# A change to a kernel

A Trainium2 kernel in Tile for eight cores. Each change is traced through the code before it is run; then its result is given, and at the end why.

## The inputs

From the reference program:

~~~python
D_MODEL = 1024
BATCH = 1
SEQ = 1024
DEPTH = 1
HEAD_DIM = 64
N_ATTN_HEADS = 8
ATTN_WIDTH = N_ATTN_HEADS * HEAD_DIM
LRU_WIDTH = D_MODEL - ATTN_WIDTH
N_LRU_BLOCKS = 8
LRU_BLOCK = LRU_WIDTH // N_LRU_BLOCKS
MIX_WIDTH = ATTN_WIDTH + LRU_WIDTH
IN_WIDTH = 3 * ATTN_WIDTH + 2 * LRU_WIDTH
CONV_WIDTH = 4
LRU_C = 8.0
D_FF = 4 * D_MODEL
BLOCK_Q = 128
EPS = 1e-6
kernel_name = 'hymba_style_rglru_stickbreaking_block'
_drawn_inputs = setup_float32
def setup_float32(seed: int = 0) -> dict:
    key = jax.random.key(0)
    ks = jax.random.split(key, 17)
    f32 = jnp.float32
    nrm = lambda kk, shape, s: jax.random.normal(kk, shape, f32) * s
    a0 = jax.random.uniform(ks[10], (DEPTH, LRU_WIDTH), f32, minval=0.9, maxval=0.999)
    return {
        'x': jax.random.normal(ks[0], (BATCH, SEQ, D_MODEL), f32),
        'norm1_g': 1.0 + nrm(ks[1], (DEPTH, D_MODEL), 0.02),
        'w_in': nrm(ks[2], (DEPTH, D_MODEL, IN_WIDTH), D_MODEL ** -0.5),
        'conv_w': nrm(ks[3], (DEPTH, CONV_WIDTH, LRU_WIDTH), CONV_WIDTH ** -0.5),
        'conv_b': nrm(ks[4], (DEPTH, LRU_WIDTH), 0.01),
        'w_rg': nrm(ks[5], (DEPTH, N_LRU_BLOCKS, LRU_BLOCK, LRU_BLOCK), LRU_BLOCK ** -0.5),
        'b_rg': nrm(ks[6], (DEPTH, LRU_WIDTH), 0.01),
        'w_ig': nrm(ks[7], (DEPTH, N_LRU_BLOCKS, LRU_BLOCK, LRU_BLOCK), LRU_BLOCK ** -0.5),
        'b_ig': nrm(ks[8], (DEPTH, LRU_WIDTH), 0.01),
        'lru_lambda': jnp.log(a0) - jnp.log1p(-a0),
        'q_norm_g': 1.0 + nrm(ks[11], (DEPTH, HEAD_DIM), 0.02),
        'k_norm_g': 1.0 + nrm(ks[12], (DEPTH, HEAD_DIM), 0.02),
        'w_out': nrm(ks[13], (DEPTH, MIX_WIDTH, D_MODEL), MIX_WIDTH ** -0.5),
        'norm2_g': 1.0 + nrm(ks[14], (DEPTH, D_MODEL), 0.02),
        'w_up': nrm(ks[15], (DEPTH, D_MODEL, D_FF), D_MODEL ** -0.5),
        'w_down': nrm(ks[16], (DEPTH, D_FF, D_MODEL), D_FF ** -0.5),
    }
def setup_float32(seed=0):
    import zlib
    import numpy as np
    out = dict(_drawn_inputs(seed))
    spreads = {}
    factors = {'norm1_g': 4.154,
     'conv_b': 5.414,
     'b_rg': 33.672,
     'b_ig': 31.594,
     'q_norm_g': 8.0,
     'k_norm_g': 8.0,
     'norm2_g': 9.248}
    for name, (base, spread) in spreads.items():
        noise = np.random.default_rng([zlib.crc32(name.encode()), seed]).standard_normal(out[name].shape)
        drawn = base * np.exp(spread * noise) if base else spread * noise
        out[name] = __import__('jax').numpy.asarray(drawn.astype(out[name].dtype))
    for name, factor in factors.items():
        out[name] = (out[name] * factor).astype(out[name].dtype)
    return out
def setup_inputs():
    return {k: jnp.asarray(v).astype(jnp.bfloat16) for k, v in setup_float32(0).items()}
~~~

## The kernel

This version passes the check below.

~~~python
from contextlib import ExitStack
import concourse.bass as bass
import concourse.tile as tile
from concourse import mybir
F32 = mybir.dt.float32
BF16 = mybir.dt.bfloat16
ALU = mybir.AluOpType
ACT = mybir.ActivationFunctionType
AX = mybir.AxisListType
_N_CORES = 8
EPS = 1e-6
ALL = ("core_a", "core_b", "hbm")
def input_shard_spec():
    return {
        "conv_w": (None, None, ALL),
        "conv_b": (None, ALL),
        "b_rg": (None, ALL),
        "b_ig": (None, ALL),
        "lru_lambda": (None, ALL),
        "w_rg": (None, ALL, None, None),
        "w_ig": (None, ALL, None, None),
        "w_up": (None, None, "hbm"),
        "w_down": (None, "hbm", None),
    }
def rev(ap):
    a = [list(d) for d in ap.ap]
    step, num = a[-1]
    a[-1] = [-step, num]
    return bass.AP(tensor=ap.tensor, offset=ap.offset + step * (num - 1), ap=a)
def kernel(tc, ins, outs):
    nc = tc.nc
    out = outs[0][0]
    x = ins["x"][0]
    w_in = ins["w_in"][0]
    w_out = ins["w_out"][0]
    w_up = ins["w_up"][0]
    w_down = ins["w_down"][0]
    V, S, G, T, Y = nc.vector, nc.scalar, nc.gpsimd, nc.tensor, nc.sync
    with ExitStack() as es:
        cst = es.enter_context(tc.sbuf_pool(name="cst", bufs=1))
        l1 = es.enter_context(tc.sbuf_pool(name="l1", bufs=1))
        wk = es.enter_context(tc.sbuf_pool(name="wk", bufs=2))
        sm = es.enter_context(tc.sbuf_pool(name="sm", bufs=2))
        ps = es.enter_context(tc.psum_pool(name="ps", bufs=2))
        pid_y = Y.partition_id()
        es.enter_context(tc.manual_schedule())
        S.preload_act_table_set("sigmoid_and_others")
        hT = [cst.tile([128, 8, 8, 64], BF16, name=f"hT{c}") for c in range(2)]
        mixr = [cst.tile([128, 8, 128], BF16, name=f"mixr{c}") for c in range(2)]
        res = [[hT[c][:].rearrange("p r k t -> p r (k t)"), cst.tile([128, 8, 512], BF16, name=f"res{c}")[:]] for c in range(2)]
        shared = [t[:] for t in hT + mixr] + [res[0][1], res[1][1]]
        cc = es.enter_context(tc.collective(replica_groups=[list(range(8))], shared_outs=shared, sems=8))
        sems = list(cc.sems)
        wz = l1.tile([128, 512], BF16, tag="fin", name="wz")
        V.memset(wz[:], 0.0)
        ident = cst.tile([128, 128], BF16, name="ident")
        mask = cst.tile([128, 128], BF16, name="mask")
        G.memset(ident[:], 1.0)
        G.memset(mask[:], 0.0)
        G.affine_select(out=ident[:], in_=ident[:], pattern=[[-1, 128]], compare_op=ALU.is_equal, fill=0.0, base=0, channel_multiplier=1)
        G.affine_select(out=mask[:], in_=mask[:], pattern=[[-1, 128]], compare_op=ALU.is_gt, fill=-1e30, base=0, channel_multiplier=1)
        mhalf = cst.tile([128, 4], F32, name="mhalf")
        V.memset(mhalf[:], -0.5)
        lnb = cst.tile([128, 1], F32, name="lnb")
        V.memset(lnb[:], 1e-18)
        Ib = []
        for b in range(2):
            t = cst.tile([128, 1025], F32, name=f"I{b}")
            V.memset(t[:, 1024:1025], 1.0)
            Ib.append(t)
        X = [cst.tile([128, 259], BF16, name=f"X{c}") for c in range(2)]
        V.memset(X[0][64:128, 0:3], 0.0)
        wrg = cst.tile([128, 128], BF16, name="wrg")
        wig = cst.tile([128, 128], BF16, name="wig")
        V.memset(wrg[:], 0.0)
        V.memset(wig[:], 0.0)
        xown = l1.tile([128, 1024], BF16, tag="x2b", name="xown")
        for c in range(2):
            Y.dma_start(out=xown[c * 64:(c + 1) * 64, :], in_=x[bass.ds(pid_y * 64 + c * 512, 64), :])
        prow1 = cst.tile([8, 128], BF16, name="prow1")
        Y.dma_start(out=prow1[:], in_=ins["norm1_g"][0].rearrange("(r c) -> r c", c=128))
        win = cst.tile([128, 8, 5, 64], BF16, name="win")
        w_in_v = w_in.rearrange("(k p) c -> p k c", p=128)
        for j in (3, 4, 0, 1, 2):
            Y.dma_start(out=win[:, :, j, :], in_=w_in_v[:, :, bass.ds(pid_y * 64 + j * 512, 64)])
        def dup(ap):
            r = ap.shape[0]
            return ap.unsqueeze(1).to_broadcast([r, 2, 64])
        prow = cst.tile([18, 128], BF16, name="prow")
        def prd(a, b):
            return prow[a:b, :].rearrange("r (h c) -> r h c", h=2)
        for r, nm in ((12, "conv_b"), (13, "b_rg"), (14, "b_ig"), (15, "lru_lambda"), (16, "q_norm_g"), (17, "k_norm_g")):
            G.dma_start(out=prd(r, r + 1), in_=dup(ins[nm][:, :]))
        Y.dma_start(out=prd(8, 12), in_=dup(ins["conv_w"][0]))
        Y.dma_start(out=prow[0:8, :], in_=ins["norm2_g"][0].rearrange("(r c) -> r c", c=128))
        for t, nm in ((wrg, "w_rg"), (wig, "w_ig")):
            for h in range(2):
                Y.dma_start(out=t[h * 64:(h + 1) * 64, h * 64:(h + 1) * 64], in_=ins[nm][0, 0])
        def warm(n, nm):
            t = ps.tile([128, 512], F32, tag="z", name=nm)
            for _ in range(n):
                T.matmul(t[:], lhsT=wz[:, 0:128], rhs=wz[:], start=True, stop=True)
        warm(8, "warm0")
        ss = cst.tile([128, 4], F32, name="ss")
        jk = [sm.tile([128, 512], BF16, tag="sq", name=f"jk{b}") for b in range(2)]
        S.activation(jk[0][:], xown[:, 0:512], ACT.Square, accum_out=ss[:, 0:1])
        V.scalar_tensor_tensor(out=jk[1][:], in0=xown[:, 512:1024], scalar=1.0, in1=xown[:, 512:1024], op0=ALU.mult, op1=ALU.mult, accum_out=ss[:, 1:2])
        V.tensor_tensor(out=ss[:, 2:3], in0=ss[:, 0:1], in1=ss[:, 1:2], op=ALU.add)
        V.tensor_scalar(out=ss[:, 2:3], in0=ss[:, 2:3], scalar1=1.0 / 1024, scalar2=EPS, op0=ALU.mult, op1=ALU.add)
        G.tensor_tensor(out=ss[:, 3:4], in0=ss[:, 2:3], in1=mhalf[:, 0:1], op=ALU.pow)
        dg = cst.tile([128, 128], BF16, name="dg")
        V.tensor_scalar(out=dg[:], in0=ident[:], scalar1=ss[:, 3:4], scalar2=None, op0=ALU.mult)
        hown = l1.tile([128, 2, 8, 64], BF16, tag="h2", name="hown")
        hps = [ps.tile([128, 4, 2, 64], F32, tag="mm", bufs=3, name=f"hps{b}") for b in range(2)]
        for k in range(8):
            T.matmul(hps[k // 4][:, k % 4].rearrange("p c t -> p (c t)"), lhsT=xown[:, k * 128:(k + 1) * 128], rhs=dg[:], start=True, stop=True)
        pp1_ps = ps.tile([128, 8], BF16, tag="ms", bufs=1, name="pp1_ps")
        T.transpose(pp1_ps[:], prow1[:], ident[0:8, 0:8])
        warm(4, "warm1")
        pp_ps = ps.tile([128, 18], BF16, tag="ms", bufs=1, name="pp_ps")
        T.transpose(pp_ps[:], prow[:], ident[0:18, 0:18])
        warm(8, "warm2")
        for c in range(2):
            V.tensor_copy(out=hown[:, c, 0:4, :], in_=hps[0][:, :, c, :])
            S.copy(hown[:, c, 4:8, :], hps[1][:, :, c, :])
            inc = cc.remote_dma_broadcast_einops(hT[c][:].rearrange("p r k t -> p r (k t)"), hown[:, c].rearrange("p k t -> p (k t)"), remote_sem=sems[c], repeat="R p f -> S p R f")
            cc.wait_inc(sems[c], inc, acquire=[hT[c][:]])
        scr = cst.tile([1, 8], BF16, name="scr")
        xo = [cst.tile([128, 1024], BF16, name=f"xo{c}") for c in range(2)]
        wo = cst.tile([128, 8, 1024], BF16, name="wo")
        wu = cst.tile([128, 8, 2048], BF16, name="wu")
        wd = cst.tile([128, 16, 1024], BF16, name="wd")
        def load_wu(n):
            Y.dma_start(out=wu[:, :, n * 512:(n + 1) * 512], in_=w_up.rearrange("(k p) f -> p k f", p=128)[:, :, n * 512:(n + 1) * 512])
        def load_wd(hf, q):
            Y.dma_start(out=wd[:, 8 * q:8 * q + 8, hf * 512:(hf + 1) * 512], in_=w_down.rearrange("(m p) d -> p m d", p=128)[:, 8 * q:8 * q + 8, hf * 512:(hf + 1) * 512])
        def late_weights():
            Y.dma_start(out=scr[0:1, 1:2], in_=mixr[0][0:1, 0, 0:1])
            for n in range(1, 4):
                load_wu(n)
            for hf in range(2):
                for q in range(2):
                    load_wd(hf, q)
        pp1 = cst.tile([128, 8], F32, name="pp1")
        V.tensor_copy(out=pp1[:], in_=pp1_ps[:])
        for k in range(8):
            V.tensor_scalar(out=win[:, k], in0=win[:, k], scalar1=pp1[:, k:k + 1], scalar2=None, op0=ALU.mult)
        pp = cst.tile([128, 18], F32, name="pp")
        V.tensor_copy(out=pp[:], in_=pp_ps[:])
        gqk = cst.tile([128, 1], F32, name="gqk")
        bh = cst.tile([128, 2], F32, name="bh")
        dcv = cst.tile([128, 4, 128], BF16, name="dcv")
        sp2 = cst.tile([128, 1], F32, name="sp2")
        nsp4 = cst.tile([128, 1], F32, name="nsp4")
        def params():
            V.tensor_tensor(out=gqk[:], in0=pp[:, 16:17], in1=pp[:, 17:18], op=ALU.mult)
            V.tensor_scalar(out=bh[:], in0=pp[:, 13:15], scalar1=0.5, scalar2=None, op0=ALU.mult)
            for k in range(4):
                V.tensor_scalar(out=dcv[:, k, :], in0=ident[:], scalar1=pp[:, 8 + k:9 + k], scalar2=None, op0=ALU.mult)
            S.activation(sp2[:], pp[:, 15:16], ACT.Softplus, scale=-1.0)
            S.preload_act_table_set("sigmoid_and_others")
            V.tensor_scalar(out=sp2[:], in0=sp2[:], scalar1=2.0, scalar2=None, op0=ALU.mult)
            V.tensor_scalar(out=nsp4[:], in0=sp2[:], scalar1=-2.0, scalar2=None, op0=ALU.mult)
        vt = cst.tile([128, 8, 64], BF16, name="vt")
        qT = cst.tile([64, 1024], BF16, name="qT")
        kT = cst.tile([64, 1024], BF16, name="kT")
        mix = [cst.tile([128, 4, 2, 128], BF16, name=f"mix{c}") for c in range(2)]
        gls = [cst.tile([128, 256], BF16, name=f"gl{c}") for c in range(2)]
        carry = cst.tile([128, 4], F32, name="carry")
        live = {}
        def hr(c, *hs):
            for h in hs:
                t = wk.tile([128, 8, 4, 64], BF16, tag="hr", name=f"hr{c}{h}")
                V.tensor_copy(out=t[:], in_=hT[c][:, 4 * h:4 * h + 4].rearrange("p r k t -> p k r t"))
                live["hr", c, h] = t
        def xg_mm(c):
            xg = ps.tile([128, 512], F32, tag="mm", bufs=3, name=f"xg{c}")
            for k in range(8):
                T.matmul(xg[:], lhsT=win[:, k, 3:5, :].rearrange("p j c -> p (j c)"), rhs=hT[c][:, :, k, :], start=(k == 0), stop=(k == 7))
            live["xg", c] = xg
        def xg_ev(c):
            Xc, xg = X[c], live["xg", c]
            V.tensor_copy(out=Xc[0:64, 0:259], in_=xg[0:64, 253:512])
            if c == 0:
                V.tensor_copy(out=X[1][64:128, 0:3], in_=xg[0:64, 509:512])
        def xg_ev2(c):
            Xc, xg = X[c], live["xg", c]
            S.copy(Xc[64:128, 3:259], xg[0:64, 0:256])
            S.copy(gls[c][0:64, :], xg[64:128, 256:512])
            S.copy(gls[c][64:128, :], xg[64:128, 0:256])
        def qkv_mm(c, h):
            i = 4 * c + 2 * h
            t = live["hr", c, h]
            pj = ps.tile([128, 2, 256], F32, tag="mm", bufs=3, name=f"pj{i}")
            for a in range(2):
                for k in range(8):
                    T.matmul(pj[:, a, 0:192], lhsT=t[:, k, 2 * a:2 * a + 2, :].rearrange("p r t -> p (r t)"), rhs=win[:, k, 0:3, :].rearrange("p j c -> p (j c)"), start=(k == 0), stop=(k == 7))
            live["pj", c, h] = pj
        def qkv_sq(c, h):
            i = 4 * c + 2 * h
            pj = live["pj", c, h]
            sq = sm.tile([128, 2, 128], F32, tag="sq", name=f"sq{i}")
            S.activation(sq[:], pj[:, :, 0:128], ACT.Square)
            live["sq", c, h] = sq
        def qkv_v(c, h):
            i = 4 * c + 2 * h
            S.copy(vt[:, i:i + 2, :], live["pj", c, h][:, :, 128:192])
        def qkv_st(c, h):
            i = 4 * c + 2 * h
            st = sm.tile([128, 2, 4], F32, tag="st", name=f"st{i}")
            V.tensor_reduce(out=st[:, 0, :], in_=live["sq", c, h][:].rearrange("p a (j b) -> p (a j) b", j=2), axis=AX.X, op=ALU.add)
            V.tensor_scalar(out=st[:, 0, :], in0=st[:, 0, :], scalar1=64.0 * EPS, scalar2=None, op0=ALU.add)
            live["st", c, h] = st
        def qkv_pow(c, h):
            st = live["st", c, h]
            G.tensor_tensor(out=st[:, 1, :], in0=st[:, 0, :], in1=mhalf[:], op=ALU.pow)
        def qk_n(c, h):
            i = 4 * c + 2 * h
            pj, st = live["pj", c, h], live["st", c, h]
            qk = sm.tile([128, 2, 2, 64], BF16, tag="qk", name=f"qk{i}")
            V.tensor_tensor(out=qk[:], in0=pj[:, :, 0:128].rearrange("p a (j b) -> p a j b", j=2), in1=st[:, 1, :].rearrange("p (a j) -> p a j", a=2).unsqueeze(3).to_broadcast([128, 2, 2, 64]), op=ALU.mult)
            live["qk", c, h] = qk
        def qk_t(c, h):
            i = 4 * c + 2 * h
            qk = live["qk", c, h]
            qkT = ps.tile([128, 2, 128], BF16, tag="ms", bufs=1, name=f"qkT{i}")
            live["qkT", c, h] = qkT
            for a in range(2):
                T.transpose(qkT[:, a, :], qk[:, a].rearrange("p j b -> p (j b)"), ident[:])
            V.tensor_scalar(out=qT[:, i * 128:(i + 2) * 128], in0=qkT[0:64].rearrange("p a t -> p (a t)"), scalar1=gqk[0:64, :], scalar2=None, op0=ALU.mult)
        def k_ev(c, h):
            i = 4 * c + 2 * h
            qkT = live["qkT", c, h]
            S.copy(kT[:, i * 128:(i + 2) * 128], qkT[64:128].rearrange("p a t -> p (a t)"))
        def Z(i):
            n = (i + 1) * 128
            s = wk.tile([128, 1024], F32, tag="s", name=f"s{i}")
            for k0 in range(0, n, 512):
                m = min(512, n - k0)
                z = ps.tile([128, 512], F32, tag="z", name=f"z{i}_{k0}")
                last = k0 + m == n
                T.matmul(z[:, 0:m], lhsT=qT[:, i * 128:(i + 1) * 128], rhs=kT[:, k0:k0 + m], start=True, stop=not last)
                if last:
                    T.matmul(z[:, m - 128:m], lhsT=ident[:], rhs=mask[:], start=False, stop=True)
                live["z", i, k0] = z
            live["s", i] = s
        def SG(i):
            n = (i + 1) * 128
            for k0 in range(0, n, 512):
                m = min(512, n - k0)
                S.activation(live["s", i][:, k0:k0 + m], live["z", i, k0][:, 0:m], ACT.Sigmoid, scale=-8.0)
        def SC(i):
            n = (i + 1) * 128
            o = 1024 - n
            I = Ib[i % 2]
            sr = rev(live["s", i][:, 0:n])
            V.tensor_tensor_scan(out=rev(I[:, o:1024]), data0=sr, data1=sr, initial=1.0, op0=ALU.mult, op1=ALU.min)
            w = wk.tile([128, 1024], BF16, tag="w", name=f"w{i}")
            G.tensor_tensor(out=w[:, 0:n], in0=I[:, o + 1:1025], in1=I[:, o:1024], op=ALU.subtract)
            live["w", i] = w
        def W(i):
            w = live["w", i]
            tp = ps.tile([128, 8, 128], BF16, tag="tp", name=f"wtp{i}")
            for k in range(i + 1):
                T.transpose(tp[:, k, :], w[:, k * 128:(k + 1) * 128], ident[:])
            live["wtp", i] = tp
        def WE(i, eng=None):
            tp = live["wtp", i]
            wT = wk.tile([128, 8, 128], BF16, tag="wT", name=f"wT{i}")
            if eng is V:
                V.tensor_copy(out=wT[:, 0:i + 1], in_=tp[:, 0:i + 1])
            else:
                S.copy(wT[:, 0:i + 1], tp[:, 0:i + 1])
            live["wT", i] = wT
        def PV(i):
            c, wT = i // 4, live["wT", i]
            po = ps.tile([64, 128], F32, tag="ms", bufs=1, name=f"po{i}")
            for k in range(i + 1):
                T.matmul(po[:], lhsT=vt[:, k, :], rhs=wT[:, k, :], start=(k == 0), stop=(k == i))
            live["po", i] = po
        def MX(i):
            c, po = i // 4, live["po", i]
            S.copy(mix[c][0:64, i % 4, :, :], po[:].unsqueeze(1).to_broadcast([64, 2, 128]))
        def lt(nm, c, dt=F32):
            t = l1.tile([128, 256], dt, tag=nm, name=f"{nm}{c}")
            live[nm, c] = t
            return t
        def lru_u(c):
            gl, Xc = gls[c][:], X[c]
            u_ps = ps.tile([128, 256], F32, tag="z", name=f"u_ps{c}")
            for k in range(4):
                T.matmul(u_ps[:], lhsT=dcv[:, k, :], rhs=Xc[:, k:k + 256], start=(k == 0), stop=(k == 3))
            u = lt("u", c, BF16)
            S.activation(u[:], u_ps[:], ACT.Identity, bias=pp[:, 12:13])
        def lru_g2(c):
            gl = gls[c][:]
            g2 = lt("g2", c)
            S.activation(g2[:], gl, ACT.Square, scale=0.044715 ** 0.5)
            V.scalar_tensor_tensor(out=g2[:], in0=g2[:], scalar=1.0, in1=gl, op0=ALU.add, op1=ALU.mult)
        def lru_g(c):
            u = live["u", c]
            ri = ps.tile([128, 2, 256], F32, tag="z", name=f"ri{c}")
            T.matmul(ri[:, 0, :], lhsT=wrg[:], rhs=u[:], start=True, stop=True)
            T.matmul(ri[:, 1, :], lhsT=wig[:], rhs=u[:], start=True, stop=True)
            live["ri", c] = ri
        def lru_r(c):
            ri = live["ri", c]
            S.activation(lt("tr", c)[:], ri[:, 0, :], ACT.Tanh, bias=bh[:, 0:1], scale=0.5)
            S.activation(lt("ti", c)[:], ri[:, 1, :], ACT.Tanh, bias=bh[:, 1:2], scale=0.5)
        def lru_t(c):
            S.activation(lt("th", c)[:], live["tr", c][:], ACT.Tanh, bias=sp2[:], scale=sp2[:])
        def lru_tg(c):
            tg = lt("tg", c)
            S.activation(tg[:], live["g2", c][:], ACT.Tanh, scale=(2.0 / 3.141592653589793) ** 0.5)
        def lru_v(c):
            b = lt("b", c)
            V.scalar_tensor_tensor(out=b[:], in0=live["ti", c][:], scalar=1.0, in1=live["u", c][:], op0=ALU.add, op1=ALU.mult)
        def lru_vg(c):
            tg = live["tg", c]
            V.scalar_tensor_tensor(out=tg[:], in0=tg[:], scalar=1.0, in1=gls[c][:], op0=ALU.add, op1=ALU.mult)
        def lru_e(c):
            th, l1t, l2t, a, sq = live["th", c], lt("l1t", c), lt("l2t", c), lt("a", c), lt("sqt", c)
            S.preload_act_table_set("natural_log_exp_and_others")
            S.activation(l1t[:], th[:], ACT.Ln, bias=lnb[:])
            S.activation(l2t[:], th[:], ACT.Ln, bias=1.0)
            S.activation(a[:], live["tr", c][:], ACT.Exp, scale=nsp4[:], bias=nsp4[:])
        def lru_e2(c):
            l1t, l2t = live["l1t", c], live["l2t", c]
            V.scalar_tensor_tensor(out=l1t[:], in0=l1t[:], scalar=0.5, in1=l2t[:], op0=ALU.mult, op1=ALU.subtract)
        def lru_f(c):
            S.activation(live["sqt", c][:], live["l1t", c][:], ACT.Exp)
            S.preload_act_table_set("sigmoid_and_others")
        def lru_h(c):
            a, b, sq, tg = live["a", c], live["b", c], live["sqt", c], live["tg", c]
            V.scalar_tensor_tensor(out=b[:], in0=b[:], scalar=0.5, in1=sq[:], op0=ALU.mult, op1=ALU.mult)
            h = lt("h", c)
            init = 0.0 if c == 0 else carry[64:128, 1:2]
            V.tensor_tensor_scan(out=h[64:128, :], data0=a[64:128, :], data1=b[64:128, :], initial=init, op0=ALU.mult, op1=ALU.add)
            V.tensor_copy(out=carry[0:64, 0:1], in_=h[64:128, 255:256])
            for q in range(2):
                sl = slice(64 * (1 - q), 64 * (1 - q) + 64)
                if q == 1:
                    V.tensor_tensor_scan(out=h[sl, :], data0=a[sl, :], data1=b[sl, :], initial=carry[0:64, 0:1], op0=ALU.mult, op1=ALU.add)
                    if c == 0:
                        V.tensor_copy(out=carry[64:128, 1:2], in_=h[0:64, 255:256])
                for e in range(2):
                    (G if q == 0 else V).tensor_tensor(out=mix[c][64:128, 2 * q:2 * q + 2, e, :], in0=h[sl, :].rearrange("p (a b) -> p a b", a=2), in1=tg[sl, :].rearrange("p (a b) -> p a b", a=2), op=ALU.mult)
        def a2a(c):
            inc = cc.remote_dma_broadcast_einops(mixr[c][:], mix[c][:].rearrange("p a b t -> p (a b t)"), remote_sem=sems[2 + c], rearrange="R p (S t) -> S p R t")
            cc.wait_inc(sems[2 + c], inc, acquire=[mixr[c][:]])
        def y_mm(c, hf):
            y = ps.tile([128, 512], F32, tag="mm", bufs=3, name=f"y{c}{hf}")
            sl = slice(hf * 512, hf * 512 + 512)
            T.matmul(y[:], lhsT=ident[:], rhs=xo[c][:, sl], start=True, stop=False)
            for k in range(8):
                T.matmul(y[:], lhsT=mixr[c][:, k, :], rhs=wo[:, k, sl], start=False, stop=(k == 7))
            if hf == 0:
                live["x2", c] = l1.tile([128, 1024], F32, tag="x2", name=f"x2{c}")
                live["x2b", c] = l1.tile([128, 1024], BF16, tag="x2b", name=f"x2b{c}")
                live["h2", c] = l1.tile([128, 8, 128], BF16, tag="h2", name=f"h2{c}")
                live["s2", c] = sm.tile([128, 4], F32, tag="s2", name=f"s2{c}")
            live["y", c, hf] = y
        def y_b(c, hf):
            sl = slice(hf * 512, hf * 512 + 512)
            S.copy(live["x2b", c][:, sl], live["y", c, hf][:])
        def y_x(c, hf):
            sl = slice(hf * 512, hf * 512 + 512)
            S.mul(live["x2", c][:, sl], live["y", c, hf][:], 0.5)
        def y_sq(c, hf):
            sl = slice(hf * 512, hf * 512 + 512)
            jk = sm.tile([128, 512], BF16, tag="sq", name=f"jk{c}{hf}")
            S.activation(jk[:], live["x2", c][:, sl], ACT.Square, scale=2.0, accum_out=live["s2", c][:, hf:hf + 1])
        def y_t(c, hf):
            if hf == 0:
                live["htp", c] = ps.tile([128, 8, 128], BF16, tag="tp", name=f"htp{c}")
            tp, x2b = live["htp", c], live["x2b", c]
            for k in range(4 * hf, 4 * hf + 4):
                T.transpose(tp[:, k, :], x2b[:, k * 128:(k + 1) * 128], ident[:])
        def y_h(c, hf):
            tp, h2 = live["htp", c], live["h2", c]
            V.tensor_tensor(out=h2[:, 4 * hf:4 * hf + 4, :], in0=tp[:, 4 * hf:4 * hf + 4, :], in1=pp[:, 4 * hf:4 * hf + 4].unsqueeze(2).to_broadcast([128, 4, 128]), op=ALU.mult)
        def up_mm(c, n):
            h2 = live["h2", c]
            if n == 0:
                live["actT", c] = l1.tile([128, 16, 128], BF16, tag="actT", name=f"actT{c}")
            up = ps.tile([128, 4, 128], F32, tag="mm", bufs=3, name=f"up{c}{n}")
            for j in range(4):
                m = 4 * n + j
                for k in range(8):
                    T.matmul(up[:, j, :], lhsT=wu[:, k, m * 128:(m + 1) * 128], rhs=h2[:, k, :], start=(k == 0), stop=(k == 7))
            live["up", c, n] = up
        def up_ev(c, n):
            ru = wk.tile([128, 4, 128], BF16, tag="ru", name=f"ru{c}{n}")
            S.activation(ru[:], live["up", c, n][:], ACT.Relu)
            live["ru", c, n] = ru
        def up_a(c, n):
            ru = live["ru", c, n]
            V.tensor_tensor(out=live["actT", c][:, 4 * n:4 * n + 4, :], in0=ru[:], in1=ru[:], op=ALU.mult)
        def r2_v(c):
            s2 = live["s2", c]
            r2 = sm.tile([128, 2], F32, tag="r2", name=f"r2{c}")
            V.tensor_tensor(out=r2[:, 0:1], in0=s2[:, 0:1], in1=s2[:, 1:2], op=ALU.add)
            V.tensor_scalar(out=r2[:, 0:1], in0=r2[:, 0:1], scalar1=1.0 / 1024, scalar2=EPS, op0=ALU.mult, op1=ALU.add)
            V.reciprocal(out=r2[:, 1:2], in_=r2[:, 0:1])
            live["r2", c] = r2
        def dn_mm(c, hf):
            sl = slice(hf * 512, hf * 512 + 512)
            dn = ps.tile([128, 512], F32, tag="mm", bufs=3, name=f"dn{c}{hf}")
            live["dn", c, hf] = dn
            for m in range(16):
                T.matmul(dn[:], lhsT=live["actT", c][:, m, :], rhs=wd[:, m, sl], start=(m == 0), stop=(m == 15))
        def dn_ev(c, hf):
            sl = slice(hf * 512, hf * 512 + 512)
            dn = live["dn", c, hf]
            po = wk.tile([128, 512], BF16, tag="po", name=f"pout{c}{hf}")
            V.scalar_tensor_tensor(out=po[:], in0=dn[:], scalar=live["r2", c][:, 1:2], in1=live["x2", c][:, sl], op0=ALU.mult, op1=ALU.add)
            s = sems[4 + 2 * c + hf]
            inc = cc.remote_dma_broadcast_einops(res[c][hf], po[:], remote_sem=s, repeat="R p f -> S p R f")
            cc.wait_inc(s, inc, acquire=[res[c][hf]])
        def fin(c, hf):
            sl = slice(hf * 512, hf * 512 + 512)
            rv = res[c][hf].rearrange("p (a b) f -> p a b f", b=2)
            f = l1.tile([128, 4, 512], BF16, tag="fin", name=f"fin{c}{hf}")
            V.tensor_tensor(out=f[:], in0=rv[:, :, 0], in1=rv[:, :, 1], op=ALU.add)
            Y.dma_start(out=out[c * 512:(c + 1) * 512, sl].rearrange("(a p) f -> p a f", p=128), in_=f[:])
        hr(0, 0, 1)
        Y.dma_start(out=scr[0:1, 0:1], in_=live["hr", 0, 0][0:1, 0, 0, 0:1])
        for c in range(2):
            Y.dma_start(out=xo[c][:], in_=x[bass.ds((pid_y // 2) * 128 + c * 512, 128), :])
        for h in range(2):
            Y.dma_start(out=wo[h * 64:(h + 1) * 64], in_=w_out[h * 512:(h + 1) * 512, :].rearrange("(k p) d -> p k d", p=64))
        load_wu(0)
        xg_mm(0)
        params()
        xg_ev(0)
        xg_ev2(0)
        qkv_mm(0, 0)
        qkv_sq(0, 0)
        qkv_st(0, 0)
        qkv_pow(0, 0)
        qkv_v(0, 0)
        qkv_mm(0, 1)
        qkv_sq(0, 1)
        qkv_v(0, 1)
        lru_u(0)
        qkv_st(0, 1)
        qkv_pow(0, 1)
        qk_n(0, 0)
        lru_g(0)
        lru_r(0)
        qk_t(0, 0)
        k_ev(0, 0)
        Z(0)
        Z(1)
        SG(0)
        SG(1)
        qk_n(0, 1)
        lru_g2(0)
        qk_t(0, 1)
        k_ev(0, 1)
        SC(0)
        SC(1)
        lru_t(0)
        Z(2)
        Z(3)
        SG(2)
        lru_tg(0)
        SG(3)
        lru_v(0)
        hr(1, 0)
        SC(2)
        SC(3)
        W(0)
        W(1)
        lru_e(0)
        xg_mm(1)
        hr(1, 1)
        WE(0, V)
        WE(1, V)
        PV(0)
        lru_e2(0)
        lru_vg(0)
        W(2)
        qkv_mm(1, 0)
        qkv_sq(1, 0)
        lru_f(0)
        WE(2)
        MX(0)
        PV(1)
        MX(1)
        W(3)
        PV(2)
        WE(3)
        MX(2)
        lru_h(0)
        PV(3)
        MX(3)
        a2a(0)
        qkv_mm(1, 1)
        late_weights()
        qkv_v(1, 0)
        qkv_sq(1, 1)
        qkv_st(1, 0)
        qkv_pow(1, 0)
        xg_ev(1)
        xg_ev2(1)
        qkv_v(1, 1)
        qkv_st(1, 1)
        qkv_pow(1, 1)
        lru_u(1)
        qk_n(1, 0)
        qk_n(1, 1)
        y_mm(0, 0)
        qk_t(1, 0)
        y_b(0, 0)
        k_ev(1, 0)
        lru_g(1)
        y_mm(0, 1)
        qk_t(1, 1)
        k_ev(1, 1)
        y_x(0, 0)
        lru_r(1)
        y_t(0, 0)
        y_h(0, 0)
        y_b(0, 1)
        Z(4)
        y_t(0, 1)
        y_h(0, 1)
        SG(4)
        SC(4)
        lru_t(1)
        lru_g2(1)
        y_x(0, 1)
        up_mm(0, 0)
        lru_v(1)
        lru_tg(1)
        Z(5)
        SG(5)
        SC(5)
        up_ev(0, 0)
        up_mm(0, 1)
        lru_e(1)
        lru_vg(1)
        lru_e2(1)
        up_a(0, 0)
        Z(6)
        up_ev(0, 1)
        lru_f(1)
        SG(6)
        W(4)
        WE(4)
        up_mm(0, 2)
        SC(6)
        up_a(0, 1)
        Z(7)
        SG(7)
        W(5)
        WE(5)
        PV(4)
        MX(4)
        up_ev(0, 2)
        up_mm(0, 3)
        lru_h(1)
        up_a(0, 2)
        SC(7)
        PV(5)
        MX(5)
        up_ev(0, 3)
        y_sq(0, 0)
        y_sq(0, 1)
        up_a(0, 3)
        r2_v(0)
        dn_mm(0, 0)
        W(6)
        WE(6)
        dn_mm(0, 1)
        dn_ev(0, 0)
        PV(6)
        MX(6)
        W(7)
        WE(7)
        PV(7)
        MX(7)
        a2a(1)
        dn_ev(0, 1)
        y_mm(1, 0)
        y_b(1, 0)
        y_mm(1, 1)
        y_x(1, 0)
        y_t(1, 0)
        y_h(1, 0)
        y_b(1, 1)
        y_t(1, 1)
        y_h(1, 1)
        y_x(1, 1)
        up_mm(1, 0)
        up_ev(1, 0)
        up_a(1, 0)
        fin(0, 0)
        up_mm(1, 1)
        up_ev(1, 1)
        up_a(1, 1)
        fin(0, 1)
        up_mm(1, 2)
        up_ev(1, 2)
        up_a(1, 2)
        up_mm(1, 3)
        up_ev(1, 3)
        up_a(1, 3)
        y_sq(1, 0)
        y_sq(1, 1)
        r2_v(1)
        dn_mm(1, 0)
        dn_ev(1, 0)
        dn_mm(1, 1)
        dn_ev(1, 1)
        fin(1, 0)
        fin(1, 1)
~~~

## The check

Each version is built for the chip and then run in the instruction-level simulator with its race detector on. The run must end, and the outputs must be finite and agree with the reference within bounds. A version can fail by a data race, a semaphore race, a deadlock, NaN or inf, wrong values, a read of memory that it has not written, or a refusal by the build. The simulator fills memory that was never written with NaN and refuses most reads of bytes that still belong to an earlier tile. Tile gives a tile its slot at its first write; tiles of one tag take their slots in the order in which the code first writes them, while other ready work may be reordered; a deadlock over slots is found when the kernel is built.

## Change 1, to the kernel above

~~~diff
--- before.py
+++ after.py
@@ -329,6 +329,7 @@
             V.scalar_tensor_tensor(out=l1t[:], in0=l1t[:], scalar=0.5, in1=l2t[:], op0=ALU.mult, op1=ALU.subtract)
         def lru_f(c):
             S.activation(live["sqt", c][:], live["l1t", c][:], ACT.Exp)
+        def tanh_set():
             S.preload_act_table_set("sigmoid_and_others")
         def lru_h(c):
             a, b, sq, tg = live["a", c], live["b", c], live["sqt", c], live["tg", c]
@@ -355,7 +356,7 @@
             for k in range(8):
                 T.matmul(y[:], lhsT=mixr[c][:, k, :], rhs=wo[:, k, sl], start=False, stop=(k == 7))
             if hf == 0:
-                live["x2", c] = l1.tile([128, 1024], F32, tag="x2", name=f"x2{c}")
+                live["x2", c] = wk.tile([128, 1024], F32, tag="hr", name=f"x2{c}")
                 live["x2b", c] = l1.tile([128, 1024], BF16, tag="x2b", name=f"x2b{c}")
                 live["h2", c] = l1.tile([128, 8, 128], BF16, tag="h2", name=f"h2{c}")
                 live["s2", c] = sm.tile([128, 4], F32, tag="s2", name=f"s2{c}")
@@ -403,11 +404,11 @@
             V.tensor_scalar(out=r2[:, 0:1], in0=r2[:, 0:1], scalar1=1.0 / 1024, scalar2=EPS, op0=ALU.mult, op1=ALU.add)
             V.reciprocal(out=r2[:, 1:2], in_=r2[:, 0:1])
             live["r2", c] = r2
-        def dn_mm(c, hf):
+        def dn_mm(c, hf, m0, m1):
             sl = slice(hf * 512, hf * 512 + 512)
-            dn = ps.tile([128, 512], F32, tag="mm", bufs=3, name=f"dn{c}{hf}")
+            dn = live.get(("dn", c, hf)) or ps.tile([128, 512], F32, tag="mm", bufs=3, name=f"dn{c}{hf}")
             live["dn", c, hf] = dn
-            for m in range(16):
+            for m in range(m0, m1):
                 T.matmul(dn[:], lhsT=live["actT", c][:, m, :], rhs=wd[:, m, sl], start=(m == 0), stop=(m == 15))
         def dn_ev(c, hf):
             sl = slice(hf * 512, hf * 512 + 512)
@@ -439,160 +440,163 @@
         qkv_st(0, 0)
         qkv_pow(0, 0)
         qkv_v(0, 0)
+        lru_u(0)
         qkv_mm(0, 1)
+        lru_g(0)
         qkv_sq(0, 1)
-        qkv_v(0, 1)
-        lru_u(0)
+        lru_r(0)
         qkv_st(0, 1)
         qkv_pow(0, 1)
         qk_n(0, 0)
-        lru_g(0)
-        lru_r(0)
         qk_t(0, 0)
         k_ev(0, 0)
+        qkv_v(0, 1)
         Z(0)
         Z(1)
         SG(0)
         SG(1)
         qk_n(0, 1)
-        lru_g2(0)
         qk_t(0, 1)
         k_ev(0, 1)
+        lru_t(0)
+        lru_g2(0)
         SC(0)
         SC(1)
-        lru_t(0)
         Z(2)
         Z(3)
         SG(2)
+        SG(3)
         lru_tg(0)
-        SG(3)
         lru_v(0)
         hr(1, 0)
         SC(2)
+        xg_mm(1)
+        lru_e(0)
         SC(3)
         W(0)
         W(1)
-        lru_e(0)
-        xg_mm(1)
-        hr(1, 1)
         WE(0, V)
         WE(1, V)
+        lru_e2(0)
+        W(2)
+        WE(2)
         PV(0)
-        lru_e2(0)
-        lru_vg(0)
-        W(2)
-        qkv_mm(1, 0)
-        qkv_sq(1, 0)
+        PV(1)
+        W(3)
         lru_f(0)
-        WE(2)
         MX(0)
-        PV(1)
         MX(1)
-        W(3)
         PV(2)
         WE(3)
+        lru_vg(0)
+        lru_h(0)
         MX(2)
-        lru_h(0)
         PV(3)
         MX(3)
         a2a(0)
+        hr(1, 1)
+        qkv_mm(1, 0)
         qkv_mm(1, 1)
         late_weights()
-        qkv_v(1, 0)
+        tanh_set()
+        qkv_sq(1, 0)
         qkv_sq(1, 1)
         qkv_st(1, 0)
         qkv_pow(1, 0)
+        qkv_st(1, 1)
+        qkv_pow(1, 1)
         xg_ev(1)
         xg_ev2(1)
+        qkv_v(1, 0)
         qkv_v(1, 1)
-        qkv_st(1, 1)
-        qkv_pow(1, 1)
         lru_u(1)
         qk_n(1, 0)
         qk_n(1, 1)
         y_mm(0, 0)
         qk_t(1, 0)
-        y_b(0, 0)
         k_ev(1, 0)
         lru_g(1)
+        y_b(0, 0)
+        qk_t(1, 1)
         y_mm(0, 1)
-        qk_t(1, 1)
         k_ev(1, 1)
+        lru_r(1)
         y_x(0, 0)
-        lru_r(1)
         y_t(0, 0)
         y_h(0, 0)
+        Z(4)
         y_b(0, 1)
-        Z(4)
         y_t(0, 1)
         y_h(0, 1)
         SG(4)
         SC(4)
-        lru_t(1)
-        lru_g2(1)
-        y_x(0, 1)
-        up_mm(0, 0)
-        lru_v(1)
-        lru_tg(1)
         Z(5)
         SG(5)
+        y_x(0, 1)
         SC(5)
+        lru_t(1)
+        up_mm(0, 0)
+        lru_g2(1)
+        lru_tg(1)
+        Z(6)
         up_ev(0, 0)
-        up_mm(0, 1)
-        lru_e(1)
-        lru_vg(1)
-        lru_e2(1)
-        up_a(0, 0)
-        Z(6)
-        up_ev(0, 1)
-        lru_f(1)
         SG(6)
         W(4)
+        SC(6)
+        up_a(0, 0)
         WE(4)
+        up_mm(0, 1)
+        Z(7)
+        up_ev(0, 1)
+        SG(7)
+        lru_v(1)
+        SC(7)
+        W(5)
+        PV(4)
+        lru_e(1)
         up_mm(0, 2)
-        SC(6)
         up_a(0, 1)
-        Z(7)
-        SG(7)
-        W(5)
         WE(5)
-        PV(4)
+        lru_e2(1)
         MX(4)
+        lru_f(1)
         up_ev(0, 2)
-        up_mm(0, 3)
+        lru_vg(1)
         lru_h(1)
         up_a(0, 2)
-        SC(7)
+        W(6)
         PV(5)
+        up_mm(0, 3)
+        WE(6)
         MX(5)
         up_ev(0, 3)
+        up_a(0, 3)
+        W(7)
+        PV(6)
+        WE(7)
+        MX(6)
         y_sq(0, 0)
         y_sq(0, 1)
-        up_a(0, 3)
         r2_v(0)
-        dn_mm(0, 0)
-        W(6)
-        WE(6)
-        dn_mm(0, 1)
-        dn_ev(0, 0)
-        PV(6)
-        MX(6)
-        W(7)
-        WE(7)
+        dn_mm(0, 0, 0, 8)
         PV(7)
         MX(7)
         a2a(1)
-        dn_ev(0, 1)
+        dn_mm(0, 0, 8, 16)
+        dn_ev(0, 0)
         y_mm(1, 0)
         y_b(1, 0)
+        y_x(1, 0)
         y_mm(1, 1)
-        y_x(1, 0)
         y_t(1, 0)
         y_h(1, 0)
+        dn_mm(0, 1, 0, 8)
         y_b(1, 1)
+        y_x(1, 1)
         y_t(1, 1)
         y_h(1, 1)
-        y_x(1, 1)
+        dn_mm(0, 1, 8, 16)
+        dn_ev(0, 1)
         up_mm(1, 0)
         up_ev(1, 0)
         up_a(1, 0)
@@ -610,9 +614,9 @@
         y_sq(1, 0)
         y_sq(1, 1)
         r2_v(1)
-        dn_mm(1, 0)
+        dn_mm(1, 0, 0, 16)
         dn_ev(1, 0)
-        dn_mm(1, 1)
+        dn_mm(1, 1, 0, 16)
         dn_ev(1, 1)
         fin(1, 0)
         fin(1, 1)
~~~

### Trace

1. Hunks in the diff's order.
 - `lru_f` loses `S.preload_act_table_set("sigmoid_and_others")`, which becomes `tanh_set()`, called once.
 - `x2` moves from `l1` tag "x2" to `wk` tag "hr" (two slots).
 - `dn_mm` takes `m0, m1` and fetches an open tile with `live.get(...) or ps.tile(...)`.
 - The call list is reordered. Chunk-0 LRU calls come earlier. `WE(2)` precedes `PV(0)`, and `PV(1)` precedes `MX(0)`. `hr(1, 1)` and `qkv_mm(1, 0)` follow `a2a(0)`. `a2a(1)` precedes `dn_ev(0, 0)`. The `dn` groups are split in halves.

2. Table sets. Does any Sigmoid or Tanh run under the log/exp set?
 - Chunk 0: SG(0) to SG(3), `lru_r`, `lru_t` and `lru_tg` all precede `lru_e(0)`. Up to `tanh_set()`, ScalarE runs Ln, Exp, WE(2), WE(3) and MX copies.
 - `tanh_set()` precedes `lru_r(1)` and SG(4).
 - Chunk 1: SG(7), `lru_t(1)` and `lru_tg(1)` precede `lru_e(1)`. After `lru_f(1)` only Relu, copies, `mul` and Square remain. The Trainium skill's page on ScalarE says cheap functions such as relu and copy sit in every set, and that the compiler back end inserts needed loads. Square is not named there, but `qkv_sq` and `y_sq` are covered by that insertion.

3. `x2` in tag "hr". An `hr` tile is 8·4·64·2 = 4096 bytes per partition, and `x2` is 1024·4 = 4096.
 - First writes run hr00 slot 0, hr01 slot 1, hr10 slot 0, hr11 slot 1, x20 slot 0 (`y_x(0, 0)`), x21 slot 1 (`y_x(1, 0)`).
 - x20 needs `qkv_mm(1, 0)` finished, and x21 needs `qkv_mm(1, 1)`. Both precede on TensorE and wait on nothing later.
 - x20 lives until `dn_ev(0, 1)`, but nothing takes slot 0 after it. Space shrinks by one 4096-byte tile.

4. Tag "mm", three banks: hps0 0, hps1 1, xg0 2, pj0 0, pj2 1, xg1 2, pj4 0, pj6 1, y00 2, y01 0, up00 1, up01 2, up02 0, up03 1, dn00 2, y10 0, y11 1, dn01 2, up10 0, up11 1, up12 2.
 - y00 needs `xg_ev(1)` and `xg_ev2(1)`, both issued before. y01 needs `qk_n(1, 0)`, before. dn00 needs `up_ev(0, 1)`, before.
 - dn01 needs `dn_ev(0, 0)`, which sits before `y_mm(1, 0)`. up12 needs `dn_ev(0, 1)`, issued before `up_mm(1, 0)`.
 - No chain turns back.

5. Split accumulation. Does something clear dn00 between m=7 and m=8?
 - m=0 has `start`, m=7 and m=8 neither flag, m=15 `stop`. Between the halves, TensorE runs PV(7) in the "ms" bank. Inside dn01, `y_t(1, 1)` writes the "tp" bank.
 - The skill's PSUM page limits a first matmul's clear to its own bank, so the half sums survive. The second call finds the stored tile under `("dn", 0, hf)`; the key is absent on the first call. An ordinary object is truthy; no printed line says otherwise.

6. Tag "wT", two slots, with `WE(2)` ahead of `PV(0)`. Is this a cycle?
 - wT2 takes wT0's slot, so ScalarE's `WE(2)` waits for PV(0). TensorE runs W(2) and then PV(0). PV(0) needs wT0, written by VectorE's `WE(0, V)`, and the "ms" slot last read by `k_ev(0, 1)`. Neither comes after `WE(2)` on ScalarE.
 - A first write placed before the old tile's last reader is already built in the base: `SC(2)` writes w2 over w0 before `W(0)` reads it. The order in itself is therefore accepted, and what matters is whether a cycle exists.

7. Tag "ms", one slot.
 - TensorE: W(2), PV(0), PV(1), W(3), PV(2). ScalarE: WE(2), `lru_f(0)`, MX(0), MX(1), WE(3), MX(2).
 - PV(1) waits for MX(0), which waits for PV(0) and for `lru_f(0)`. `lru_f(0)` waits for `lru_e2(0)` on VectorE, which follows WE(1) and needs only `lru_e(0)`, earlier on ScalarE.
 - MX(1) follows PV(1); W(3) uses wtp1's slot, freed by WE(1); PV(2) follows MX(1); WE(3) needs W(3) and PV(1). The chain runs forward.
 - Later: k_ev(1, 0) precedes qk_t(1, 1), MX(4) precedes PV(5), MX(5) PV(6), MX(6) PV(7).

8. Tags "w", "tp", "z", "s".
 - GpSimd's w2 waits for W(0), behind `xg_mm(1)` on TensorE, which needs hT1 and bank 2. w7 waits for W(5), which needs w5 and htp0's slot, freed by `y_h(0, 1)`. Nothing there needs w7.
 - "tp": wtp4 follows WE(3), wtp5 follows `y_h(0, 1)`, wtp6 WE(4), wtp7 WE(5), htp1 WE(6).
 - "z": u_ps0, ri0, z0, z1; z1 needs `lru_r(0)`, before. Z(4) takes both banks after `lru_u(1)` and `lru_r(1)`. Z(5), Z(6) and Z(7) each follow the previous SG.
 - s6 follows SC(4), and s7 follows SC(5).

9. Moved LRU reads.
 - `lru_u(0)` reads `dcv` and `pp` (from `params`) and X[0], filled by `xg_ev`, `xg_ev2` and the memset of columns 0–2.
 - `lru_g2` precedes `lru_tg` in both chunks, `lru_v` and `lru_vg` precede `lru_h`, and `lru_e2` precedes `lru_f`.
 - Single-slot tags: u1, tr1 and ti1 follow `lru_v(0)` and `lru_e(0)`. tg1 and b1 follow `lru_h(0)`.
 - `qkv_v(0, 1)` now comes later but precedes PV(2), the first reader of vt[2].

10. Remote writes. `res[0][0]` is hT[0]. Can a peer's `dn_ev(0, 0)` land while hT[0] is still read?
 - The peer's data needs `y_mm(0)`, hence this core's `a2a(0)`, which carries heads computed from hr00, hr01 and xg0. All hT[0] reads feed that send.
 - `hr(1, 1)` moved past `a2a(0)` but reads hT[1], overwritten only after `a2a(1)`, whose mix depends on it.
 - `a2a(1)` before `dn_ev(0, 0)` is the same order on every core. Its wait needs PV(7), MX(7) and `lru_h(1)`, none of which need `dn_ev(0, 0)`. The semaphores differ: sems[3] and sems[4].
 - All of MX(4..7) and `lru_h(1)` precede the send.

11. Weighing. No fault was met. The riskiest access is `WE(2)` into wT0's slot with PV(1) ahead of MX(0); it closes because PV(0) depends only on `WE(0, V)` and `k_ev(0, 1)`. The residual doubt is the builder's handling of such slot order. The version is expected to pass.

Verdict before the run: it passes the check (chance of passing: 87 in 100).

### Result

The version passed the check.

## Why change 1 passed

A near version deadlocked:

~~~text
concourse.bass_interp.DeadlockException: Deadlock detected!
Tile x21_945 (needed by I-950, InstActivation from kernel.py::369) is waiting for a slot of tag 'x2' of pool 'l1' (bufs=1); all of that tag's slots are held by x20_568.
If the tiles on a line above must be live at the same time, raise bufs= for their tag or give some of them another tag.
Core 0, ins I-976, InstTensorCopy from kernel.py::366 deadlocked waiting for instruction I-950, InstActivation from kernel.py::369 to start in instruction I-976
Core 0, ins I-977, InstActivation from kernel.py::369 deadlocked waiting for instruction I-976, InstTensorCopy from kernel.py::366 to start in instruction I-977
[cut]
~~~

From that version to this one:

~~~diff
--- before.py
+++ after.py
@@ -357,5 +357,5 @@
                 T.matmul(y[:], lhsT=mixr[c][:, k, :], rhs=wo[:, k, sl], start=False, stop=(k == 7))
             if hf == 0:
-                live["x2", c] = l1.tile([128, 1024], F32, tag="x2", name=f"x2{c}")
+                live["x2", c] = wk.tile([128, 1024], F32, tag="hr", name=f"x2{c}")
                 live["x2b", c] = l1.tile([128, 1024], BF16, tag="x2b", name=f"x2b{c}")
                 live["h2", c] = l1.tile([128, 8, 128], BF16, tag="h2", name=f"h2{c}")
~~~

The easiest place to break is `x2`, because this change moves `dn_ev(0, 1)`, the last reader of x20, behind `y_x(1, 0)`, the first writer of x21.

The near version kept `l1.tile(..., tag="x2")` with one slot. That closes a cycle:
- `y_x(1, 0)` waits for `dn_ev(0, 1)` to release x20.
- `dn_ev(0, 1)` needs `dn_mm(0, 1, 8, 16)`, queued on TensorE behind `y_t(1, 1)`.
- `y_t(1, 1)` needs `y_b(1, 1)`, queued on ScalarE behind `y_x(1, 0)`.

The message names x21 waiting on x20 for I-950. I-976 and I-977 are likely `y_b(1, 1)` and `y_x(1, 1)`.

The line `live["x2", c] = wk.tile([128, 1024], F32, tag="hr", ...)` removes the wait. The tag "hr" of pool `wk` has two slots, so x20 replaces hr10 and x21 replaces hr11. Their last readers, `qkv_mm(1, 0)` and `qkv_mm(1, 1)`, precede on TensorE. Both tiles may live at once.

In the earlier kernel the single slot was enough, since `dn_ev(0, 1)` stood before `y_mm(1, 0)`.

The rule, from the check's text and the message, is that a slot is taken at the first write and stays held while the old tile is live, here until its last reader.

On a chip. No chip run of this version is shown, and a pass in the simulator leaves that open.

The trace in hindsight. The forecast was right. Step 3 decided it: 4096 bytes each, x20 in slot 0, x21 in slot 1, old readers earlier. It did not say that one slot would have deadlocked, and step 11 ranked `WE(2)` above it.

False words:
- Step 1, "Chunk-0 LRU calls come earlier": `lru_g2(0)`, `lru_tg(0)` and `lru_vg(0)` move later.
- Step 1, "The `dn` groups are split in halves": only those of chunk 0 are; chunk 1 is still called with `0, 16`.
- Step 9, "`dcv` and `pp` (from `params`)": `params` writes `dcv` and only reads `pp`, which is copied from `pp_ps` before it. Both are ready before `lru_u(0)`.
- Step 10, "Its wait needs PV(7), MX(7) and `lru_h(1)`": `cc.wait_inc` executes nothing by default; the send needs them.
- Step 11, "depends only on `WE(0, V)` and `k_ev(0, 1)`": PV(0) also reads `vt` from `qkv_v(0, 0)`, and `qk_t(0, 1)`'s VectorE multiply also reads the old "ms" tile. Both are earlier, so the closure stands.

The pass settles the doubt over slot order here.

To carry over. When a reordering moves a tile's last reader behind the next same-tag tile's first write, count the tag's slots and follow the engine queues from that write back to that reader.
